# A change to a kernel

A Trainium2 kernel in raw Bass for eight cores. Each change is traced through the code before it is run; then its result is given, and at the end why.

## The inputs

From the reference program:

~~~python
D_MODEL = 1024
BATCH = 1
SEQ = 1024
DEPTH = 1
N_MEM = 256
MEM_HEADS = 4
MEM_HEAD_DIM = D_MODEL // MEM_HEADS
HEAD_DIM = 64
SWA_HEADS = D_MODEL // HEAD_DIM
SWA_KV_HEADS = 4
WINDOW = 128
BLOCK = 128
REL_BUCKETS = 32
REL_MAX_DIST = 128
CONV_WIDTH = D_MODEL
CONV_K = 3
D_FF = 2816
EPS = 1e-6
NEG_INF = -1e30
POS_PAD = 1 << 30
Q_WIDTH = SWA_HEADS * HEAD_DIM
KV_WIDTH = SWA_KV_HEADS * HEAD_DIM
IN_WIDTHS = (Q_WIDTH, KV_WIDTH, KV_WIDTH, CONV_WIDTH, CONV_WIDTH, CONV_WIDTH, D_MODEL, D_MODEL)
IN_WIDTH = Q_WIDTH + 2 * KV_WIDTH + 3 * CONV_WIDTH + 2 * D_MODEL
kernel_name = "hybrid_gated_swa_shortconv_macaron"
_drawn_inputs = setup_inputs
def setup_inputs(seed: int = 0) -> dict:
    key = jax.random.key(seed)
    ks = jax.random.split(key, 24)
    f32 = jnp.float32
    def dense(k, shape, fan_in):
        return jax.random.normal(k, shape, f32) * (fan_in ** -0.5)
    def gain(k, shape):
        return 1.0 + 0.05 * jax.random.normal(k, shape, f32)
    L = DEPTH
    x = jax.random.normal(ks[0], (BATCH, SEQ, D_MODEL), f32)
    mem = jax.random.normal(ks[1], (BATCH, N_MEM, D_MODEL), f32)
    offsets = jax.random.randint(ks[2], (BATCH, 1), 0, 1024, dtype=jnp.int32)
    positions = offsets + jnp.arange(SEQ, dtype=jnp.int32)[None, :]
    return {
        "x": x,
        "mem": mem,
        "positions": positions,
        "rel_bias": 0.5 * jax.random.normal(ks[3], (REL_BUCKETS, SWA_HEADS), f32),
        "ffn1_norm": gain(ks[4], (L, D_MODEL)),
        "ffn1_w_gu": dense(ks[5], (L, D_MODEL, 2 * D_FF), D_MODEL),
        "ffn1_w_down": dense(ks[6], (L, D_FF, D_MODEL), D_FF),
        "mix_norm": gain(ks[7], (L, D_MODEL)),
        "w_in": dense(ks[8], (L, D_MODEL, IN_WIDTH), D_MODEL),
        "sinks": 0.5 * jax.random.normal(ks[9], (L, SWA_HEADS), f32),
        "conv_w": dense(ks[10], (L, CONV_K, CONV_WIDTH), CONV_K),
        "w_out": dense(ks[11], (L, D_MODEL, D_MODEL), D_MODEL),
        "xattn_norm": gain(ks[12], (L, D_MODEL)),
        "mem_norm": gain(ks[13], (L, D_MODEL)),
        "xattn_wq": dense(ks[14], (L, D_MODEL, D_MODEL), D_MODEL),
        "xattn_wkv": dense(ks[15], (L, D_MODEL, 2 * D_MODEL), D_MODEL),
        "xattn_wo": dense(ks[16], (L, D_MODEL, D_MODEL), D_MODEL),
        "ffn2_norm": gain(ks[17], (L, D_MODEL)),
        "ffn2_w_gu": dense(ks[18], (L, D_MODEL, 2 * D_FF), D_MODEL),
        "ffn2_w_down": dense(ks[19], (L, D_FF, D_MODEL), D_FF),
        "final_norm": gain(ks[20], (D_MODEL,)),
    }
def setup_inputs(seed=0):
    import zlib
    import numpy as np
    out = dict(_drawn_inputs(seed))
    spreads = {}
    factors = {'sinks': 8.0, 'xattn_norm': 8.0, 'mem_norm': 8.0, 'ffn2_norm': 3.254}
    for name, (base, spread) in spreads.items():
        noise = np.random.default_rng([zlib.crc32(name.encode()), seed]).standard_normal(out[name].shape)
        drawn = base * np.exp(spread * noise) if base else spread * noise
        out[name] = __import__('jax').numpy.asarray(drawn.astype(out[name].dtype))
    for name, factor in factors.items():
        out[name] = (out[name] * factor).astype(out[name].dtype)
    return out
~~~

## The kernel

This version passes the check below. Parts that the changes do not touch are left out, as marked.

~~~python
from contextlib import ExitStack
import numpy as np
import concourse.bass as bass
from concourse import mybir
F32, F32R, BF16, I32 = mybir.dt.float32, mybir.dt.float32r, mybir.dt.bfloat16, mybir.dt.int32
ALU, ACT, AX = mybir.AluOpType, mybir.ActivationFunctionType, mybir.AxisListType
CORES = 8
P = 128
D, S, F, M = 1024, 1024, 2816, 256
HALF = 512
DT, MT = D // P, M // P
HEADS, KVH, HD = 16, 4, 64
GROUP = HEADS // KVH
PAIRS = HEADS // 2
MEM_HEADS, MHD = 4, 256
BUCKETS, MAX_DIST, WINDOW = 32, 128, 128
EPS, MASKED = 1e-6, 1e30
POS_PAD, POS_HIGH = 1 << 30, 1 << 16
KEYS = 2 * P
TAPS = 3
CONV_TOK = P + TAPS - 1
BLOCK = 1024
FC = 256
CHUNKS = F // FC
BIAS_ROUNDS = 8
MEM_AT = 6
KPR = KEYS // 4 // BIAS_ROUNDS
RAW, SPLIT = 8, 6
WARM_UP = 15
def stream():
    def ffn(n):
        for c in range(CHUNKS):
            yield ("gu", n, c), 4
            if c >= 2:
                yield ("down", n, c - 2), 2
        yield ("down", n, CHUNKS - 2), 2
        yield ("down", n, CHUNKS - 1), 2
# ... lines 38 to 55 left out
    for c in range(2):
        yield ("mv", c), 4
    for c in range(2):
        yield ("xo", c), 4
    yield from ffn(1)
FIRST, END = {}, {}
BLOCKS = 0
for _step, _n in stream():
    FIRST[_step] = BLOCKS
    BLOCKS += _n
    END[_step] = BLOCKS
HALVED = 4
XT_PARTS = (0, 1, 2, 4, 6, DT)
CONSTS = (5 * DT, 4 * HEADS, 2, DT * TAPS, HEADS)
AT_GAINS, AT_TABLE, AT_LIMITS, AT_CONV, AT_SINKS, CONST_COLS = (sum(CONSTS[:n]) for n in range(len(CONSTS) + 1))
SLOTS = DT + 12
SCORE_SLOT = (1, 2, 4, 5, 7, 8, 10, 11)
TURN_SLOT = tuple(s + 2 for s in SCORE_SLOT)
VALUE_SLOT = tuple(s + 3 for s in SCORE_SLOT)
CONV_TURN_SLOT = 14
GATES = ("b0", "b1", "ga0", "gc0", "ga1", "gc1")
GATE_BANK = {name: 4 + n % 3 for n, name in enumerate(GATES)}
MK_BANK = (6, 7, 6, 7, 6, 7, 6, 7)
GAIN_MEM = 4
AHEAD_PAIRS = [FIRST[("down", 1, c)] // 2 for c in (1, 4, 7)]
AHEAD_AT = [FIRST[("mv", 0)] + n for n in (10, 14, 18)]
RING = [m for m in range(BLOCKS // 2) if m not in AHEAD_PAIRS]
def slot_end(i):
    return END[("cu", i)] if i < DT else FIRST[("b0",)] + 2 * (i - DT + 1)
MEM_AFTER = FIRST[("gu", 0, MEM_AT - 2)]
def hs(h):
    return slice(h * HALF, (h + 1) * HALF)
def tok(t):
    return slice(t * P, (t + 1) * P)
def build(nc, x, xT, mem, memT, weights, consts, places, final_gain, out):
    with ExitStack() as ctx:
        def sb(name, shape, dt=F32):
            return ctx.enter_context(nc.sbuf_tensor(name, shape, dt))
        def sem(name):
            return ctx.enter_context(nc.semaphore(name))
        def overlay(*groups):
            size = lambda g: sum(int(np.prod(s[1:])) * (2 if d == BF16 else 4) for _, s, d in g)
            found, biggest = [], max(groups, key=size)
            for g in groups:
                if g is not biggest:
                    with ExitStack() as inner:
                        found += [inner.enter_context(nc.sbuf_tensor(*t)) for t in g]
            found += [ctx.enter_context(nc.sbuf_tensor(*t)) for t in biggest]
            byname = {t.name: t for t in found}
            return [byname[n] for g in groups for n, _, _ in g]
        raw = sb("raw", [P, RAW, BLOCK])
        wsp = sb("wsp", [P, SPLIT, 2, BLOCK], F32R)
        xs = sb("xs", [P, 2, D])
        hT = sb("hT", [P, 2, DT, 2 * P], F32R)
        memhT, gfin, result = overlay([("memhT", [P, 2, DT, M], F32R)],
                                      [("gfin", [P, D], F32), ("result", [P, D], F32)])
        kmT, ipos, ihigh, ilow, fhigh, flow, dhigh, dlow, wrap, mask, near = overlay(
            [("kmT", [P, DT, M], F32)],
            [("ipos", [P, 3 * P + 3], I32), ("ihigh", [P, 3 * P + 3], I32), ("ilow", [P, 3 * P + 3], I32),
             ("fhigh", [P, 3 * P + 3], F32), ("flow", [P, 3 * P + 3], F32), ("dhigh", [P, 2 * KEYS], F32),
             ("dlow", [P, 2 * KEYS], F32), ("wrap", [P, 2 * KEYS], F32), ("mask", [P, KEYS], F32),
             ("near", [P, KEYS], BF16)])
        bias, vm = overlay([("bias", [P, HEADS, KEYS + 1], F32)], [("vm", [P, MT, D], F32)])
        (sil, act, actT, early, memx, memtok, hot, inrange, rep,
         qtok, att, qT, pt, xqT, kz, vv, cv, ktok, gc, rbc, cuw, cuv, ahead_pad, ahead) = overlay(
            [("sil", [P, 2, 2, FC], F32), ("act", [P, 2, 2, FC], F32), ("actT", [P, 2, 2, 2 * FC], F32R),
             ("early", [P, DT, 2 * P], F32), ("memx", [P, DT, M], F32), ("memtok", [P, MT, D], F32),
             ("hot", [P, KPR, P], F32R), ("inrange", [P, KPR * P], BF16), ("rep", [P, 2, KPR * P], BF16)],
            [("qtok", [P, D], F32), ("att", [P, 2, HALF], F32), ("qT", [P, 2, DT, P], F32R),
             ("pt", [P, 2, 4 * P], F32), ("xqT", [P, DT, P], F32),
             ("kz", [P, 2, 2, 2, KEYS], F32R), ("vv", [P, 2, KVH * HD], F32), ("cv", [P, DT, P], F32),
             ("ktok", [P, 2, KVH * HD], F32), ("gc", [P, HALF], F32),
             ("rbc", [P, 2 * P], F32), ("cuw", [P, 2, 2, CONV_TOK], F32), ("cuv", [P, 2, CONV_TOK], F32)],
            [("ahead_pad", [P, 2 * D + 2 * DT * P + 16 * P], F32), ("ahead", [P, 2 * len(AHEAD_PAIRS), BLOCK], F32)])
        junk = sb("junk", [P, D], BF16)
        held = sb("held", [P, CONST_COLS])
        ident = sb("ident", [P, P])
        ones = sb("ones", [P, P])
        diag = sb("diag", [P, 2, P])
        epst = sb("epst", [P, 1])
        tabs = sb("tabs", [P, 2, 4 * HEADS], F32R)
        ss = sb("ss", [P, 2])
        rstd = sb("rstd", [P, 6, 2])
        qscale = sb("qscale", [P, 2])
        nmx = sb("nmx", [P, HEADS])
        rsum = sb("rsum", [P, HEADS])
        rden = sb("rden", [P, HEADS])
        cnmx = sb("cnmx", [P, MEM_HEADS])
        crsum = sb("crsum", [P, MEM_HEADS])
        crden = sb("crden", [P, MEM_HEADS])
        bank = [ctx.enter_context(nc.psum_tensor(f"bank{n}", [P, HALF], F32))[:, :] for n in range(8)]
        rel_dram = nc.dram_tensor("rel_dram", (KEYS, P), BF16)
        raw_in = [sem(f"raw_in{n}") for n in range(RAW // 2)]
        half_in = [sem(f"half_in{k}") for k in range(2)]
        first_in = {n: sem(f"first_in{n}") for n in range(1, HALVED)}
        xT_in = [sem(f"xT_in{n}") for n in range(len(XT_PARTS) - 1)]
        half_high, half_low = sem("half_high"), sem("half_low")
        ahead_in = [sem(f"ahead_in{n}") for n in range(len(AHEAD_PAIRS))]
        high_made = sem("high_made")
        low_made = sem("low_made")
        block_done = sem("block_done")
# ... lines 157 to 176 left out
        k_made, v_made = sem("k_made"), sem("v_made")
        q_made, q_turned, qT_high, qT_low = sem("q_made"), sem("q_turned"), sem("qT_high"), sem("qT_low")
        k_turned, kz_zero, kz_high, kz_low = sem("k_turned"), sem("kz_zero"), sem("kz_high"), sem("kz_low")
        qk_done, scored, maxed, exp_done = sem("qk_done"), sem("scored"), sem("maxed"), sem("exp_done")
        p_turned, pt_made, pv_done = sem("p_turned"), sem("pt_made"), sem("pv_done")
        rden_made, values_out = sem("rden_made"), sem("values_out")
        cu_summed, cu_multiplied, rbc_squared = sem("cu_summed"), sem("cu_multiplied"), sem("rbc_squared")
        cu_high, cu_made, tap0, tap1, conv_made, conv_turned = (
            sem(n) for n in ("cu_high", "cu_made", "tap0", "tap1", "conv_made", "conv_turned"))
        gate_made = {g: sem(f"{g}_made") for g in GATES}
        bconv, att_scaled, att_gated, conv_gated, merged = (
            sem(n) for n in ("bconv", "att_scaled", "att_gated", "conv_gated", "merged"))
        m_turned, mT_high, mT_low = sem("m_turned"), sem("mT_high"), sem("mT_low")
        xq_made, xq_turned, xqT_made = (sem(n) for n in ("xq_made", "xq_turned", "xqT_made"))
        xqk_done, xmaxed, xexp_done, xrden, xnormed = (
            sem(n) for n in ("xqk_done", "xmaxed", "xexp_done", "xrden", "xnormed"))
        xp_turned, xpt_made, xpv_done, oT_high, oT_low = (
            sem(n) for n in ("xp_turned", "xpt_made", "xpv_done", "oT_high", "oT_low"))
        half_squares, gained = sem("half_squares"), [sem("gained0"), sem("gained1")]
        scaled_out = [sem("scaled_out0"), sem("scaled_out1")]
        sx = att[:, :, :].rearrange("p e (h k) -> p (e h) k", h=2)
        bg = qtok[:, :].rearrange("p (e n) -> p e n", e=2)
        ga = ktok[:, :, :].rearrange("p t n -> p (t n)")
        px = pt
        gn = held[:, AT_GAINS:AT_TABLE].rearrange("p (n c) -> p n c", n=5)
        tab, lim = held[:, AT_TABLE:AT_LIMITS], held[:, AT_LIMITS:AT_CONV]
        cw = held[:, AT_CONV:AT_SINKS].rearrange("p (c n) -> p c n", n=TAPS)
        snk = held[:, AT_SINKS:CONST_COLS]
        def come(n):
            if n // 2 in AHEAD_PAIRS:
                return ahead[:, 2 * AHEAD_PAIRS.index(n // 2) + n % 2, :]
            return raw[:, (2 * RING.index(n // 2) + n % 2) % RAW, :]
        def lows(n):
            return low_made, n + 1
        def tiles_of(f):
            return (0, 1) if f == 0 else (1,)
        def per_tile(f, c, i):
            return 2 * c + i + 1 if f == 0 else 2 * CHUNKS + c + 1
        def chunk(f, c):
            return CHUNKS * f + c + 1
        def gu_bank(f, c, i):
            if f == 0:
                return bank[i] if c == 1 else bank[4 + i]
            return bank[6 + c % 2]
        def acc_bank(f, i, half):
            return bank[2 * i + half]
        def turn_bank(f):
            return bank[6] if f == 0 else bank[2]
        def residual_bank(stage, i, half):
            return (acc_bank(0, i, half), bank[half], bank[half], acc_bank(1, i, half))[stage]
        ADDED = (0, 4, 6, 8)
        def channel(norm, kt):
            return DT * norm + kt + 1
        def values_of(s):
            return (bank[7][:, 0:4 * HD].rearrange("p (j g d) -> p j g d", j=2, g=2),
                    att[:, s // 2, :].rearrange("p (g j d) -> p j g d", g=2, j=GROUP)[:, s % 2 * 2:s % 2 * 2 + 2])
        def cu_bank(n):
            return bank[(6, 4, 5)[n % 3]]
        def x_bank(p):
            return bank[(4, 5, 2, 3)[p]]
        def tok_cols(norm):
            return slice(0, 2 * P) if norm < 2 else slice(P, 2 * P)
        block = ctx.enter_context(nc.Block())
        @block.sync
        def _(sp):
            def fetch(k):
                if k >= RAW // 2:
                    sp.wait_ge(*lows(2 * RING[k - RAW // 2] + 1))
                slot = 2 * k % RAW
                sp.dma_start(raw[:, slot:slot + 2, :].rearrange("p a n -> p (a n)"), weights[RING[k], :, :]
                             ).then_inc(raw_in[k % (RAW // 2)], 16)
            def fetch_ahead(k):
                sp.wait_ge(block_done, END[("mk", 5)])
                sp.dma_start(ahead[:, 2 * k:2 * k + 2, :].rearrange("p a n -> p (a n)"), weights[AHEAD_PAIRS[k], :, :]
                             ).then_inc(ahead_in[k], 16)
            def fetch_xT(n):
                part = slice(XT_PARTS[n], XT_PARTS[n + 1])
                sp.dma_start(early[:, part, :], xT[:, part, :]).then_inc(xT_in[n], 16)
            for k in range(2):
                fetch_xT(k)
                sp.dma_start(raw[:, 0, hs(k)], weights[0, :, hs(k)]).then_inc(half_in[k], 16)
            for n in range(1, HALVED):
                fetch_xT(n + 1)
                sp.dma_start(raw[:, n, :], weights[n // 2, :, n % 2 * BLOCK:(n % 2 + 1) * BLOCK]
                             ).then_inc(first_in[n], 16)
            for k, m in list(enumerate(RING))[HALVED // 2:]:
# ... lines 263 to 267 left out
                if 2 * m == FIRST[("gu", 1, 4)]:
                    sp.wait_ge(block_done, END[("mv", 1)])
                    sp.dma_start(gfin[:, :], bass.AP(final_gain.tensor, 0, [[0, P], [1, D]])).then_inc(gfin_in, 16)
            sp.wait_ge(scaled_out[0], 1)
            sp.dma_start(out[:, hs(0)], result[:, hs(0)]).then_inc(out_done, 16)
            sp.wait_ge(out_done, 32)
        @block.gpsimd
        def _(pool):
            def distances(r):
                for g in range(4):
                    pool.dma_start(rep[32 * g:32 * g + 32, r % 2, :],
                                   bass.AP(rel_dram, (g * KEYS // 4 + r * KPR) * P, [[0, 32], [1, KPR * P]])
                                   ).then_inc(rep_in[r % 2], 16)
# ... lines 281 to 285 left out
            pool.wait_ge(high_made, 2)
            pool.dma_start(ipos[:, :], places).then_inc(pos_in, 16)
            pool.wait_ge(const_in, 16)
            pool.tensor_scalar(tabs[:, 0, :], tab, 1.0, 0.0, ALU.mult, ALU.add).then_inc(tab_high, 1)
# ... lines 290 to 293 left out
            pool.dma_start(bass.AP(rel_dram, 0, [[P, P], [P * P, 2], [1, P]]),
                           near[:, :].rearrange("p (a q) -> p a q", a=2)).then_inc(rel_out, 16)
            pool.wait_ge(rel_out, 16)
            for r in range(2):
                distances(r)
            pool.wait_ge(high_made, MEM_AFTER)
            pool.dma_start(memtok[:, :, :], mem).then_inc(mem_in, 16)
            pool.dma_start(memx[:, :, :], memT).then_inc(mem_in, 16)
            for r in range(2, BIAS_ROUNDS):
                pool.wait_ge(hot_made, r - 1)
                distances(r)
            pool.wait_ge(block_done, END[("down", 0, CHUNKS - 1)])
            pool.memset(kz[:, :, :, :, :].bitcast(F32), 0.0).then_inc(kz_zero, 1)
            for i in range(DT):
                if i == 0:
                    pool.wait_ge(rbc_made, 2)
                    pool.tensor_tensor(rbc[:, :], rbc[:, :], rbc[:, :], ALU.mult).then_inc(rbc_squared, 1)
                    pool.wait_ge(rbc_squared, 1)
                pool.wait_ge(cu_summed, 2 * i + 2)
                if i >= 2:
                    pool.wait_ge(conv_made, i - 1)
                pool.tensor_tensor(cuv[:, i % 2, :], cuw[:, i % 2, 0, :], cuw[:, i % 2, 1, :], ALU.mult
                                   ).then_inc(cu_multiplied, 1)
                pool.wait_ge(cu_multiplied, i + 1)
                pool.tensor_tensor(cuv[:, i % 2, :], cuv[:, i % 2, :], rbc[:, 2 * P - CONV_TOK:], ALU.mult
                                   ).then_inc(cu_made, 1)
            for e in range(2):
                pool.wait_ge(gate_made[f"ga{e}"], 1)
                pool.wait_ge(att_scaled, e + 1)
                pool.tensor_tensor(att[:, e, :], att[:, e, :], ga, ALU.mult).then_inc(att_gated, 1)
            pool.wait_ge(gfin_in, 16)
            pool.wait_ge(x_added, ADDED[3] + 1)
            pool.tensor_tensor(result[:, hs(0)], xs[:, 1, hs(0)], gfin[:, hs(0)], ALU.mult).then_inc(gained[0], 1)
        @block.tensor
        def _(pe):
            def three(o, lhs, rhs, start, stop):
                pe.matmul(o, lhs[0], rhs[0], start=start, stop=False)
                pe.matmul(o, lhs[0], rhs[1], start=False, stop=False)
                return pe.matmul(o, lhs[1], rhs[0], start=False, stop=stop)
            def parts(n, a, b):
                return [wsp[:, n % SPLIT, part, a:b] for part in range(2)]
            def both(src, kt, cols):
                return [src[:, part, kt, cols] for part in range(2)]
            def rows(step, blocks, outs, tokens, source, norm=None):
                for b in blocks:
                    n = FIRST[step] + b
                    if n >= HALVED:
                        pe.wait_ge(*lows(n))
                    for k in range(2):
                        kt = 2 * b + k
                        if n < HALVED:
                            pe.wait_ge(*((half_low, n + 1), lows(n))[k])
                        if norm is not None:
                            pe.wait_ge(h_low, channel(norm, kt))
                        for o, cols in zip(outs, tokens):
                            ins = three(o, both(source, kt, cols), parts(n, k * HALF, (k + 1) * HALF),
                                        kt == 0, kt == DT - 1)
                    ins.then_inc(block_done, 1)
            def columns(n, o, source, cols):
                pe.wait_ge(*lows(n))
                for kt in range(DT):
                    ins = three(o, parts(n, kt * P, (kt + 1) * P), both(source, kt, cols), kt == 0, kt == DT - 1)
                ins.then_inc(block_done, 1)
            def conv_columns(n, o):
                pe.wait_ge(*lows(FIRST[("cu", 0)] + n))
                conv_tokens = slice(2 * P - CONV_TOK, 2 * P)
                for kt in range(DT):
                    w_high, w_low = parts(FIRST[("cu", 0)] + n, kt * P, (kt + 1) * P)
                    pe.matmul(o[:, 0:2 * CONV_TOK], w_high, hT[:, :, kt, conv_tokens], start=kt == 0, stop=False)
                    ins = pe.matmul(o[:, 0:CONV_TOK], w_low, hT[:, 0, kt, conv_tokens], start=False, stop=kt == DT - 1)
                ins.then_inc(block_done, 1)
            def gate_up(f, c, after_first_block):
                tiles = tiles_of(f)
                if f == 0 and c >= 2:
                    pe.wait_ge(act_made, per_tile(f, c - 1 - (c == 2), 1))
                if f == 1 and c >= 2:
                    pe.wait_ge(act_made, per_tile(f, c - 2, 0))
                for b in range(4):
                    rows(("gu", f, c), (b,), [gu_bank(f, c, i) for i in range(len(tiles))],
                         [tok(t) for t in tiles], hT, norm=3 * f if c == 0 else None)
                    if b == 0:
                        after_first_block()
            def turn_act(f, c):
                tiles = tiles_of(f)
                W = len(tiles) * P
                pe.wait_ge(act_made, per_tile(f, c, len(tiles) - 1))
                if c >= 1:
                    pe.wait_ge(actT_low, chunk(f, c) - 1)
# ... lines 382 to 388 left out
            def down(f, c):
                tiles = tiles_of(f)
                W = len(tiles) * P
                pe.wait_ge(actT_low, chunk(f, c))
                def product(k, half):
                    n = FIRST[("down", f, c)] + k
                    pe.wait_ge(*lows(n))
                    for i in range(len(tiles)):
                        ins = three(acc_bank(f, i, half),
                                    [actT[:, c % 2, part, k * W + i * P:k * W + (i + 1) * P] for part in range(2)],
                                    parts(n, half * HALF, (half + 1) * HALF), c == 0 and k == 0,
                                    c == CHUNKS - 1 and k == 1)
                    return ins
                if c < CHUNKS - 1:
                    for k in range(2):
                        product(k, 0)
                        product(k, 1).then_inc(block_done, 1)
                else:
                    product(0, 0)
                    product(1, 0).then_inc(half_summed, 1)
                    product(0, 1).then_inc(block_done, 1)
                    product(1, 1).then_inc(block_done, 1)
            def bias_round(r, s):
                pe.wait_ge(hot_made, r + 1)
                if (r, s) != (0, 0):
                    pe.wait_ge(bias_made, 2 * r + s)
                else:
                    pe.wait_ge(tab_ready, 1)
                for k in range(KPR // 2):
                    ins = pe.matmul(bank[7][:, k * 8 * HEADS:(k + 1) * 8 * HEADS], hot[:, s * KPR // 2 + k, :],
                                    tabs[:, :, :].rearrange("p a n -> p (a n)"), start=True, stop=True)
                ins.then_inc(bias_mm, 1)
            def spread(use, o):
                pe.wait_ge(diag_made, 2 * use + 2)
                for t in range(2):
                    ins = pe.matmul(o[:, tok(t)], ones[:, :], diag[:, t, :], start=True, stop=True)
                ins.then_inc(rbc_mm, 1)
            def turn_x(stage, p, o):
                tiles = (0, 1) if stage == 1 else (1,)
                W = len(tiles) * P
                for k in range(2):
                    for i, t in enumerate(tiles):
                        kt = 2 * p + k
                        ins = pe.transpose(o[:, k * W + i * P:k * W + (i + 1) * P], xs[:, t, kt * P:(kt + 1) * P],
                                           ident[:, :])
                ins.then_inc(x_turned, 1)
            def memory_keys(j):
                if j >= 2:
                    pe.wait_ge(mk_made, j - 1)
                columns(FIRST[("mk", j)], bank[MK_BANK[j]][:, 0:M], memhT, slice(0, M))
# ... lines 439 to 484 left out
            def turn_q(c, o):
                pe.wait_ge(q_made, c + 1)
                for k in range(4):
                    ins = pe.transpose(o[:, k * P:(k + 1) * P], qtok[:, (4 * c + k) * P:(4 * c + k + 1) * P], ident[:, :])
                ins.then_inc(q_turned, 1)
            turn_q(0, bank[5])
            def scores(j):
                if j % 4 == 0:
                    pe.wait_ge(qT_low, j // 4 + 1)
                if j == 0:
                    pe.wait_ge(kz_low, 2)
                if j < 2:
                    pe.wait_ge(v_made, 2)
                else:
                    pe.wait_ge(scored, j - 1)
                three(bank[j % 2][:, :], both(qT, j, slice(0, P)),
                      [kz[:, part, j // 4, :, :].rearrange("p g k -> p (g k)") for part in range(2)],
                      True, True).then_inc(qk_done, 1)
            def turn_weights(j):
                pe.wait_ge(exp_done, j + 1)
                if j >= 2:
                    pe.wait_ge(pt_made, j - 1)
                for g in range(2):
                    for t in range(2):
                        ins = pe.transpose(bank[2 + j % 2][:, (2 * g + t) * P:(2 * g + t + 1) * P],
                                           bias[:, pair_head(j, g), tok(t)], ident[:, :])
                ins.then_inc(p_turned, 1)
            def values(j):
                pe.wait_ge(pt_made, j + 1)
                if j == 0:
# ... lines 515 to 524 left out
            for i in range(SLOTS):
# ... lines 526 to 553 left out
                if i == CONV_TURN_SLOT:
                    pe.wait_ge(scored, PAIRS)
                    for e in range(2):
                        pe.wait_ge(conv_made, 4 * e + 4)
# ... lines 558 to 560 left out
            def turn_merged(e):
                pe.wait_ge(merged, e + 1)
                for k in range(4):
                    ins = pe.transpose(bank[2 + e][:, k * P:(k + 1) * P], att[:, e, k * P:(k + 1) * P], ident[:, :])
                ins.then_inc(m_turned, 1)
            pe.wait_ge(values_out, PAIRS // 2)
            pe.wait_ge(pt_made, PAIRS)
            memory_keys(3)
            turn_merged(0)
# ... lines 570 to 588 left out
            def turn_xq(c):
                pe.wait_ge(xq_made, c + 1)
                for k in range(4):
                    ins = pe.transpose(bank[2 + c][:, k * P:(k + 1) * P], qtok[:, (4 * c + k) * P:(4 * c + k + 1) * P],
                                       ident[:, :])
                ins.then_inc(xq_turned, 1)
            def cross_scores(pr):
                pe.wait_ge(xqT_made, pr + 1)
                if pr == 0:
                    pe.wait_ge(mk_made, 8)
                for h in (2 * pr, 2 * pr + 1):
                    for k in range(2):
                        ins = pe.matmul(bank[pr][:, h % 2 * M:(h % 2 + 1) * M], xqT[:, 2 * h + k, :], kmT[:, 2 * h + k, :],
                                        start=k == 0, stop=k == 1)
                ins.then_inc(xqk_done, 1)
            def turn_cross(pr):
                for h in (2 * pr, 2 * pr + 1):
                    pe.wait_ge(xnormed, h + 1)
                    for m in range(MT):
                        at = (h % 2 * MT + m) * P
                        ins = pe.transpose(bank[2 + pr][:, at:at + P], sx[:, h, m * P:(m + 1) * P], ident[:, :])
                ins.then_inc(xp_turned, 1)
            def cross_values(pr):
                pe.wait_ge(xpt_made, pr + 1)
                pe.wait_ge(mv_made, 2 * pr + 2)
                for h in (2 * pr, 2 * pr + 1):
                    for d in range(2):
                        at = (h % 2 * 2 + d) * P
                        for m in range(MT):
                            ins = pe.matmul(bank[6 + pr][:, at:at + P], vm[:, m, (2 * h + d) * P:(2 * h + d + 1) * P],
                                            px[:, pr, (h % 2 * MT + m) * P:(h % 2 * MT + m + 1) * P],
                                            start=m == 0, stop=m == 1)
                ins.then_inc(xpv_done, 1)
            turn_xq(0)
            v_rows = lambda c, blocks: rows(("mv", c), blocks, [bank[6 - 2 * c], bank[7 - 2 * c]],
# ... lines 624 to 639 left out
            def turn_half(half):
                pe.wait_ge(x_added, ADDED[2] + half + 1)
                for p in (2 * half, 2 * half + 1):
                    turn_x(3, p, x_bank(p))
# ... lines 644 to 653 left out
        def _(e):
            emitted = 0
            def keep(upto):
                nonlocal emitted
                for n in range(emitted, min(upto, BLOCKS)):
                    if n // 2 in AHEAD_PAIRS:
                        e.wait_ge(ahead_in[AHEAD_PAIRS.index(n // 2)], 16)
                    else:
                        turn, slot = divmod(RING.index(n // 2), RAW // 2)
                        e.wait_ge(raw_in[slot], 16 * (turn + (2 * slot >= HALVED)))
                    if n >= SPLIT:
                        e.wait_ge(block_done, n - SPLIT + 1)
                    e.activation(wsp[:, n % SPLIT, 0, :], come(n), ACT.Copy).then_inc(high_made, 1)
                emitted = max(emitted, upto)
            def after(end):
                keep(end + SPLIT - 1)
                e.wait_ge(block_done, end)
            def high(norm, kt, source):
                e.activation(hT[:, 0, kt, tok_cols(norm)], source, ACT.Copy, scale=gn[:, norm, kt:kt + 1]
                             ).then_inc(h_high, 1)
            def square_root(tiles, row, source, first):
                for n, t in enumerate(tiles):
                    if first + n:
                        e.wait_ge(squared, first + n)
                    e.activation(junk[:, :], source[:, t, :], ACT.Square, accum_out=ss[:, t:t + 1]).then_inc(squared, 1)
                e.wait_ge(squared, first + len(tiles))
                e.wait_ge(eps_made, 1)
                e.activation(rstd[:, row, tiles[0]:tiles[-1] + 1], ss[:, tiles[0]:tiles[-1] + 1], ACT.Sqrt,
                             bias=epst[:, 0:1], scale=1.0 / D).then_inc(rooted, 1)
            def high_turned(stage, p, o):
                W = 2 * P if stage == 1 else P
                e.wait_ge(x_turned, 4 * (stage - 1) + p + 1)
                for k in range(2):
                    high(stage, 2 * p + k, o[:, k * W:(k + 1) * W])
            def mk_evac(j):
                after(END[("mk", j)])
                e.activation(kmT[:, j, :], bank[MK_BANK[j]][:, 0:M], ACT.Copy).then_inc(mk_made, 1)
            e.dma_start(held[:, :], consts).then_inc(const_in, 16)
            e.wait_ge(made_consts, 2)
            e.activation(junk[:, 0:1], ones[:, 0:1], ACT.Copy)
            e.wait_ge(const_in, 16)
            for kt in range(2 * HALVED):
                n, k = divmod(kt, 2)
                if kt in XT_PARTS:
                    e.wait_ge(xT_in[XT_PARTS.index(kt)], 16)
                high(0, kt, early[:, kt, :])
                if n == 0:
# ... lines 701 to 708 left out
            def ffn(f):
                tiles = tiles_of(f)
                def actT_high_of(c):
                    e.wait_ge(act_turned, chunk(f, c))
                    e.activation(actT[:, c % 2, 0, 0:len(tiles) * 2 * P], turn_bank(f)[:, 0:len(tiles) * 2 * P], ACT.Copy
                                 ).then_inc(actT_high, 1)
                for c in range(CHUNKS):
                    after(END[("gu", f, c)])
                    if c == 0:
                        e.wait_ge(rstd_made, 1 if f == 0 else 5)
                    for i, t in enumerate(tiles):
                        e.activation(sil[:, c % 2, i, :], gu_bank(f, c, i)[:, 0:FC], ACT.Silu,
                                     scale=rstd[:, 3 if f else 0, t:t + 1]).then_inc(silu_done, 1)
                    if c >= 1:
                        actT_high_of(c - 1)
# ... lines 724 to 753 left out
            def q_evac(c):
                after(END[("q", c)])
                e.wait_ge(qscale_made, 1)
                e.activation(qtok[:, hs(c)], bank[2 + c][:, :], ACT.Copy, scale=qscale[:, 0:1]).then_inc(q_made, 1)
            def qT_high_of(c, o):
                e.wait_ge(q_turned, c + 1)
                e.activation(qT[:, 0, 4 * c:4 * c + 4, :].rearrange("p a q -> p (a q)"), o[:, :], ACT.Copy
                             ).then_inc(qT_high, 1)
# ... lines 762 to 770 left out
            def exponents(j):
                e.wait_ge(maxed, j + 1)
                for g in range(2):
                    h = pair_head(j, g)
                    ins = e.activation(bias[:, h, :], bias[:, h, :], ACT.Exp, bias=nmx[:, h:h + 1],
                                       accum_out=rsum[:, h:h + 1])
                ins.then_inc(exp_done, 1)
            def pt_of(j):
                e.wait_ge(p_turned, j + 1)
                if j >= 2:
                    e.wait_ge(pv_done, j - 1)
                e.activation(pt[:, j % 2, :], bank[2 + j % 2][:, :], ACT.Copy).then_inc(pt_made, 1)
            def gate_evac(name):
                dst = bg[:, int(name[1]), :] if name[0] == "b" else (ga if name[:2] == "ga" else gc[:, :])
                if name == "ga1":
                    e.wait_ge(att_gated, 1)
                if name == "gc1":
                    e.wait_ge(conv_gated, 1)
                e.activation(dst, bank[GATE_BANK[name]][:, :], ACT.Copy if name[0] == "b" else ACT.Sigmoid,
                             scale=rstd[:, 1, 1:2]).then_inc(gate_made[name], 1)
            def conv_high(n):
                if n >= 4:
                    e.wait_ge(cu_multiplied, n // 2 - 1)
                e.activation(cuw[:, n // 2 % 2, n % 2, :], cu_bank(n)[:, 0:CONV_TOK], ACT.Copy).then_inc(cu_high, 1)
            def value_out(s):
                e.wait_ge(pv_done, 2 * s + 2)
                sums, dst = values_of(s)
                e.activation(dst, sums, ACT.Copy).then_inc(values_out, 1)
# ... lines 799 to 820 left out
            def mT_high_of(h):
                e.wait_ge(m_turned, h + 1)
                e.activation(qT[:, 0, 4 * h:4 * h + 4, :].rearrange("p a q -> p (a q)"), bank[2 + h][:, :], ACT.Copy
                             ).then_inc(mT_high, 1)
# ... lines 825 to 837 left out
            def xq_evac(c):
                after(END[("xq", c)])
                e.wait_ge(qscale_made, 2)
                e.activation(qtok[:, hs(c)], bank[c][:, :], ACT.Copy, scale=qscale[:, 1:2]).then_inc(xq_made, 1)
            def xqT_of(c):
                e.wait_ge(xq_turned, c + 1)
                e.activation(xqT[:, 4 * c:4 * c + 4, :].rearrange("p a q -> p (a q)"), bank[2 + c][:, :], ACT.Copy
                             ).then_inc(xqT_made, 1)
            def v_evac(c):
                after(END[("mv", c)])
                for m in range(MT):
                    e.activation(vm[:, m, hs(c)], bank[6 - 2 * c + m][:, :], ACT.Copy).then_inc(mv_made, 1)
            def cross_exponents(pr):
                for h in (2 * pr, 2 * pr + 1):
                    e.wait_ge(xmaxed, pr + 1)
                    e.activation(sx[:, h, :], bank[pr][:, h % 2 * M:(h % 2 + 1) * M], ACT.Exp,
                                 bias=cnmx[:, h:h + 1], accum_out=crsum[:, h:h + 1]).then_inc(xexp_done, 1)
            def xpt_of(pr):
                e.wait_ge(xp_turned, pr + 1)
                e.activation(px[:, pr, :], bank[2 + pr][:, :], ACT.Copy).then_inc(xpt_made, 1)
            def oT_high_of(pr):
                e.wait_ge(xpv_done, pr + 1)
                e.activation(hT[:, 0, 4 * pr:4 * pr + 4, 0:P], bank[6 + pr][:, :].rearrange("p (a q) -> p a q", a=4),
                             ACT.Copy).then_inc(oT_high, 1)
# ... lines 862 to 887 left out
            e.wait_ge(half_squares, 1)
            e.activation(rstd[:, 5, 1:2], ss[:, 1:2], ACT.Sqrt, bias=rstd[:, 5, 0:1], scale=1.0 / D).then_inc(rooted, 1)
            e.wait_ge(rstd_made, 6)
            e.wait_ge(gained[1], 1)
            e.activation(result[:, hs(1)], result[:, hs(1)], ACT.Copy, scale=rstd[:, 5, 1:2]).then_inc(scaled_out[1], 1)
            e.wait_ge(scaled_out[1], 1)
            e.dma_start(out[:, hs(1)], result[:, hs(1)]).then_inc(out_done, 16)
        @block.vector
        def _(e):
            emitted = 0
            def keep(upto):
                nonlocal emitted
                for n in range(emitted, min(upto, BLOCKS)):
                    e.wait_ge(high_made, n + 1)
                    e.tensor_tensor(wsp[:, n % SPLIT, 1, :], come(n),
                                    wsp[:, n % SPLIT, 0, :].bitcast(F32), ALU.subtract).then_inc(low_made, 1)
                emitted = max(emitted, upto)
            def after(end):
                keep(end + SPLIT - 2)
                e.wait_ge(block_done, end)
            def low(norm, kt, source):
                e.wait_ge(h_high, channel(norm, kt))
                cols = tok_cols(norm)
                e.scalar_tensor_tensor(out=hT[:, 1, kt, cols], in0=source, scalar=gn[:, norm, kt:kt + 1],
                                       in1=hT[:, 0, kt, cols].bitcast(F32), op0=ALU.mult, op1=ALU.subtract
                                       ).then_inc(h_low, 1)
            def reciprocal(row, tiles, n):
                e.wait_ge(rooted, n)
                part = rstd[:, row, tiles[0]:tiles[-1] + 1]
                e.reciprocal(part, part).then_inc(rstd_made, 1)
                e.wait_ge(rstd_made, n)
            def diagonal(row):
                for t in range(2):
                    e.tensor_scalar(diag[:, t, :], ident[:, :], rstd[:, row, t:t + 1], 1.0, ALU.mult, ALU.mult
                                    ).then_inc(diag_made, 1)
            def low_turned(stage, p, o):
                W = 2 * P if stage == 1 else P
                e.wait_ge(h_high, channel(stage, 2 * p + 1))
                for k in range(2):
                    low(stage, 2 * p + k, o[:, k * W:(k + 1) * W])
            def minus(dst, source, high):
                return e.tensor_tensor(dst, source, high.bitcast(F32), ALU.subtract)
            def add_residual(stage, half, scale):
                tiles = (0, 1) if stage == 0 else (1,)
                for i, t in enumerate(tiles):
                    e.scalar_tensor_tensor(out=xs[:, t, hs(half)], in0=residual_bank(stage, i, half)[:, :], scalar=scale,
                                           in1=xs[:, t, hs(half)], op0=ALU.mult, op1=ALU.add).then_inc(x_added, 1)
            def mk_keep(j):
                keep(END[("mk", j)] + SPLIT - 2)
# ... lines 937 to 947 left out
                def step(*made):
                    nonlocal steps
                    for ins in made:
                        ins.then_inc(pos_step, 1)
                    steps += len(made)
                    e.wait_ge(pos_step, steps)
# ... lines 954 to 976 left out
            def one_hot(r):
                e.wait_ge(rep_in[r % 2], 64 * (r // 2 + 1))
                if r == 0:
                    e.wait_ge(const_in, 16)
                e.tensor_scalar(inrange[:, :], rep[:, r % 2, :], lim[:, 0:1], 1.0, ALU.is_ge, ALU.mult).then_inc(in_range, 1)
                e.wait_ge(in_range, r + 1)
                if r >= 1:
                    e.wait_ge(bias_mm, 2 * r)
                e.scalar_tensor_tensor(out=hot[:, :, :].rearrange("p k q -> p (k q)"), in0=rep[:, r % 2, :],
                                       scalar=lim[:, 1:2], in1=inrange[:, :], op0=ALU.is_lt, op1=ALU.mult
                                       ).then_inc(hot_made, 1)
            def bias_evac(r, s):
                n, keys = KPR // 2, slice(r * KPR + s * KPR // 2, r * KPR + (s + 1) * KPR // 2)
                e.wait_ge(bias_mm, 2 * r + s + 1)
                dst = bias[:, :, 0:KEYS].rearrange("p h (g k) -> p k g h", g=4)[:, keys]
                hidden = (mask[:, :].rearrange("p (g k a) -> p k g a", g=4, a=1)[:, keys]
                          .to_broadcast([P, n, 4, HEADS]))
                parts = bank[7][:, :].rearrange("p (k part g h) -> p part k g h", k=n, part=2, g=4)
                e.tensor_tensor(dst, parts[:, 0], hidden, ALU.add).then_inc(bias_masked, 1)
                e.wait_ge(bias_masked, 2 * r + s + 1)
                e.tensor_tensor(dst, parts[:, 1], dst, ALU.add).then_inc(bias_made, 1)
            def memory_scale():
                reciprocal(4, (0, 1), 2)
                diagonal(4)
            def memory_apply():
                e.wait_ge(rbc_mm, 1)
                e.tensor_copy(dlow[:, 0:M], turn_bank(0)[:, 0:M]).then_inc(rbc_made, 1)
                e.wait_ge(rbc_made, 1)
                for kt in range(DT):
                    if kt in (3, 6):
                        keep(END[("down", 0, MEM_AT - 2)] + SPLIT - 2 + kt // 3)
                    e.scalar_tensor_tensor(out=memx[:, kt, :], in0=memx[:, kt, :], scalar=gn[:, GAIN_MEM, kt:kt + 1],
                                           in1=dlow[:, 0:M], op0=ALU.mult, op1=ALU.mult).then_inc(mem_scaled, 1)
            def ffn(f):
                tiles = tiles_of(f)
                def actT_low_of(c):
                    e.wait_ge(actT_high, chunk(f, c))
                    W = len(tiles) * 2 * P
                    minus(actT[:, c % 2, 1, 0:W], turn_bank(f)[:, 0:W], actT[:, c % 2, 0, 0:W]).then_inc(actT_low, 1)
# ... lines 1016 to 1074 left out
            def qT_low_of(c, o, made, count):
                e.wait_ge(made, count)
                return minus(qT[:, 1, 4 * c:4 * c + 4, :].rearrange("p a q -> p (a q)"), o[:, :],
                             qT[:, 0, 4 * c:4 * c + 4, :].rearrange("p a q -> p (a q)"))
            qT_low_of(0, bank[5], qT_high, 1).then_inc(qT_low, 1)
            def score(j):
                h0, h1 = pair_head(j, 0), pair_head(j, 1)
                heads = slice(h0, h1 + 1, h1 - h0)
                e.wait_ge(qk_done, j + 1)
                e.tensor_tensor(bias[:, heads, 0:KEYS], bank[j % 2][:, :].rearrange("p (g k) -> p g k", g=2),
                                bias[:, heads, 0:KEYS], ALU.add).then_inc(scored, 1)
                e.wait_ge(scored, j + 1)
                if j == 0:
                    e.wait_ge(sink_set, 1)
                e.tensor_reduce(nmx[:, heads], bias[:, heads, :], AX.X, ALU.max, negate=True).then_inc(maxed, 1)
            def conv_sum(n):
                e.wait_ge(cu_high, n + 1)
                dst = cuw[:, n // 2 % 2, n % 2, :]
                e.tensor_tensor(dst, cu_bank(n)[:, CONV_TOK:2 * CONV_TOK], dst, ALU.add).then_inc(cu_summed, 1)
            def conv_taps(i):
                e.wait_ge(tap0, i + 1)
                for n, made in ((1, tap1), (2, conv_made)):
                    if n == 2:
                        e.wait_ge(tap1, i + 1)
                    e.scalar_tensor_tensor(out=cv[:, i, :], in0=cuv[:, i % 2, n:n + P], scalar=cw[:, i, n:n + 1],
                                           in1=cv[:, i, :], op0=ALU.mult, op1=ALU.add).then_inc(made, 1)
            def attention_scale(h):
                last = 4 * h + 4
                e.wait_ge(exp_done, last)
                e.reciprocal(rden[:, 8 * h:8 * h + 8], rsum[:, 8 * h:8 * h + 8]).then_inc(rden_made, 1)
                e.wait_ge(rden_made, h + 1)
                e.wait_ge(values_out, 2 * h + 2)
                e.tensor_tensor(att[:, h, :].rearrange("p (h d) -> p h d", d=HD),
                                att[:, h, :].rearrange("p (h d) -> p h d", d=HD),
                                rden[:, 8 * h:8 * h + 8].rearrange("p (h a) -> p h a", a=1).to_broadcast([P, 8, HD]),
                                ALU.mult).then_inc(att_scaled, 1)
            def gated_conv(h):
                e.wait_ge(gate_made[f"b{h}"], 1)
                e.wait_ge(conv_turned, h + 1)
                e.tensor_tensor(bg[:, h, :], bank[h][:, :], bg[:, h, :], ALU.mult).then_inc(bconv, 1)
            def merge(h):
                e.wait_ge(gate_made[f"gc{h}"], 1)
                e.wait_ge(bconv, h + 1)
                e.tensor_tensor(bg[:, h, :], bg[:, h, :], gc[:, :], ALU.mult).then_inc(conv_gated, 1)
                e.wait_ge(conv_gated, h + 1)
                e.wait_ge(att_gated, h + 1)
                e.tensor_tensor(att[:, h, :], att[:, h, :], bg[:, h, :], ALU.add).then_inc(merged, 1)
# ... lines 1122 to 1160 left out
            def cross_max(pr):
                e.wait_ge(xqk_done, pr + 1)
                e.tensor_reduce(cnmx[:, 2 * pr:2 * pr + 2], bank[pr][:, :].rearrange("p (h k) -> p h k", h=2), AX.X,
                                ALU.max, negate=True).then_inc(xmaxed, 1)
            def cross_normalise(h):
                e.wait_ge(xexp_done, h + 1)
                e.reciprocal(crden[:, h:h + 1], crsum[:, h:h + 1]).then_inc(xrden, 1)
                e.wait_ge(xrden, h + 1)
                e.tensor_scalar(sx[:, h, :], sx[:, h, :], crden[:, h:h + 1], 1.0, ALU.mult, ALU.mult).then_inc(xnormed, 1)
# ... lines 1170 to 1201 left out
def pair_head(j, g):
    return 2 * (j // GROUP) * GROUP + g * GROUP + j % GROUP
STARTS = list(range(16)) + [int(np.ceil(16 * (MAX_DIST / 16) ** (n / 16) - 1e-9)) for n in range(16)]
def weight_blocks(w):
    def moving(m):
        return m.reshape(DT // 2, 2, P, HALF).transpose(0, 2, 1, 3).reshape(-1, P, BLOCK)
    def still(m):
        return m.reshape(DT, P, P).transpose(1, 0, 2).reshape(1, P, BLOCK)
    at = np.cumsum([0, D, KVH * HD, KVH * HD, D, D, D, D, D])
    q, k, v, c, b, u, ga, gc = (w["w_in"][0][:, at[n]:at[n + 1]] for n in range(8))
# ... lines 1212 to 1236 left out
def launch_arrays(x, mem, positions, rel_bias, ffn1_norm, mix_norm, sinks, conv_w, xattn_norm, mem_norm, ffn2_norm,
                  final_norm, **w):
    def channels(a):
        return a.reshape(a.shape[0], DT, P).transpose(2, 1, 0)
    def tokens(a):
        return a.reshape(-1, P, D).transpose(1, 0, 2)
# ... lines 1243 to 1248 left out
    same = {
# ... lines 1250 to 1252 left out
        "consts": np.concatenate([gains.reshape(P, -1), table.reshape(P, -1), np.tile(limits, (4, 1)),
                                  channels(conv_w[0]).reshape(P, -1), np.tile(sinks.reshape(1, -1), (P, 1))], 1),
# ... lines 1255 to 1257 left out
    for c in range(CORES):
        near = xp[c * P:(c + 2) * P]
        pos_q, pos_k = pp[(c + 1) * P:(c + 2) * P], pp[c * P:(c + 2) * P]
        places = np.concatenate([np.tile(pos_q, (P, 1)), np.tile(pos_k, (P, 1)), pos_q.reshape(P, 1),
                                 pos_k.reshape(2, P).T], 1)
        yield {"x": tokens(near), "xT": channels(near), **same, "places": places}
INPUTS = ("x", "xT", "mem", "memT", "weights", "consts", "places", "final_gain")
def kernel(**inputs):
    from concourse.bass_utils import run_bass_kernel_spmd
    maps = [{f"in_{n}": np.ascontiguousarray(a) for n, a in arrays.items()}
            for arrays in launch_arrays(**{k: np.asarray(v) for k, v in inputs.items()})]
    nc = bass.Bass("TRN2", target_bir_lowering=False)
    args = [nc.dram_tensor(f"in_{n}", maps[0][f"in_{n}"].shape, mybir.dt.from_np(maps[0][f"in_{n}"].dtype),
                           kind="ExternalInput").ap() for n in INPUTS]
    out = nc.dram_tensor("out", (P, D), F32, kind="ExternalOutput").ap()
    build(nc, *args, out)
    results = run_bass_kernel_spmd(nc, maps, core_ids=list(range(CORES))).results
    return np.concatenate([np.asarray(r["out"]) for r in results], 0)[None]
~~~

## The check

Each version is built for the chip and then run in the instruction-level simulator with its race detector on. The run must end, and the outputs must be finite and agree with the reference within bounds. A version can fail by a data race, a semaphore race, a deadlock, NaN or inf, wrong values, a read of memory that it has not written, or a refusal by the build. The simulator fills memory that was never written with NaN and refuses most reads of bytes that still belong to an earlier tile.

## Change 1, to the kernel above

~~~diff
--- before.py
+++ after.py
@@ -77,8 +77,10 @@
 GATE_BANK = {name: 4 + n % 3 for n, name in enumerate(GATES)}
 MK_BANK = (6, 7, 6, 7, 6, 7, 6, 7)
 GAIN_MEM = 4
-AHEAD_PAIRS = [FIRST[("down", 1, c)] // 2 for c in (1, 4, 7)]
-AHEAD_AT = [FIRST[("mv", 0)] + n for n in (10, 14, 18)]
+HOMES = ("bias", "keys", "memory", "values", "weights")
+AHEAD_PAIRS = [FIRST[("down", 1, c)] // 2 for c in (1, 4, 7)] + [
+    FIRST[("gu", 1, 0)] // 2 + 1, FIRST[("gu", 1, 1)] // 2 + 1] + [FIRST[("down", 1, c)] // 2 for c in (0, 2, 3)]
+AHEAD_AT = [FIRST[("mv", 0)] + n for n in (10, 14, 16)]
 RING = [m for m in range(BLOCKS // 2) if m not in AHEAD_PAIRS]
 def slot_end(i):
     return END[("cu", i)] if i < DT else FIRST[("b0",)] + 2 * (i - DT + 1)
@@ -107,17 +109,20 @@
         wsp = sb("wsp", [P, SPLIT, 2, BLOCK], F32R)
         xs = sb("xs", [P, 2, D])
         hT = sb("hT", [P, 2, DT, 2 * P], F32R)
-        memhT, gfin, result = overlay([("memhT", [P, 2, DT, M], F32R)],
-                                      [("gfin", [P, D], F32), ("result", [P, D], F32)])
-        kmT, ipos, ihigh, ilow, fhigh, flow, dhigh, dlow, wrap, mask, near = overlay(
-            [("kmT", [P, DT, M], F32)],
+        memhT, gfin, result, ahead_memory = overlay([("memhT", [P, 2, DT, M], F32R)],
+                                                    [("gfin", [P, D], F32), ("result", [P, D], F32),
+                                                     ("ahead_memory", [P, 2, BLOCK], F32)])
+        kmT, ahead_keys, ipos, ihigh, ilow, fhigh, flow, dhigh, dlow, wrap, mask, near = overlay(
+            [("kmT", [P, DT, M], F32)], [("ahead_keys", [P, 2, BLOCK], F32)],
             [("ipos", [P, 3 * P + 3], I32), ("ihigh", [P, 3 * P + 3], I32), ("ilow", [P, 3 * P + 3], I32),
              ("fhigh", [P, 3 * P + 3], F32), ("flow", [P, 3 * P + 3], F32), ("dhigh", [P, 2 * KEYS], F32),
              ("dlow", [P, 2 * KEYS], F32), ("wrap", [P, 2 * KEYS], F32), ("mask", [P, KEYS], F32),
              ("near", [P, KEYS], BF16)])
-        bias, vm = overlay([("bias", [P, HEADS, KEYS + 1], F32)], [("vm", [P, MT, D], F32)])
+        bias, vm, ahead_bias, ahead_values = overlay(
+            [("bias", [P, HEADS, KEYS + 1], F32)], [("vm", [P, MT, D], F32), ("ahead_bias", [P, 2, BLOCK], F32)],
+            [("ahead_values", [P, 2, BLOCK], F32)])
         (sil, act, actT, early, memx, memtok, hot, inrange, rep,
-         qtok, att, qT, pt, xqT, kz, vv, cv, ktok, gc, rbc, cuw, cuv, ahead_pad, ahead) = overlay(
+         qtok, att, qT, pt, xqT, kz, vv, cv, ktok, gc, rbc, cuw, cuv, ahead_pad, ahead_weights, ahead) = overlay(
             [("sil", [P, 2, 2, FC], F32), ("act", [P, 2, 2, FC], F32), ("actT", [P, 2, 2, 2 * FC], F32R),
              ("early", [P, DT, 2 * P], F32), ("memx", [P, DT, M], F32), ("memtok", [P, MT, D], F32),
              ("hot", [P, KPR, P], F32R), ("inrange", [P, KPR * P], BF16), ("rep", [P, 2, KPR * P], BF16)],
@@ -126,7 +131,8 @@
              ("kz", [P, 2, 2, 2, KEYS], F32R), ("vv", [P, 2, KVH * HD], F32), ("cv", [P, DT, P], F32),
              ("ktok", [P, 2, KVH * HD], F32), ("gc", [P, HALF], F32),
              ("rbc", [P, 2 * P], F32), ("cuw", [P, 2, 2, CONV_TOK], F32), ("cuv", [P, 2, CONV_TOK], F32)],
-            [("ahead_pad", [P, 2 * D + 2 * DT * P + 16 * P], F32), ("ahead", [P, 2 * len(AHEAD_PAIRS), BLOCK], F32)])
+            [("ahead_pad", [P, 2 * D + DT * P + 8 * P], F32), ("ahead_weights", [P, 2, BLOCK], F32),
+             ("ahead", [P, 6, BLOCK], F32)])
         junk = sb("junk", [P, D], BF16)
         held = sb("held", [P, CONST_COLS])
         ident = sb("ident", [P, P])
@@ -198,13 +204,16 @@
         bg = qtok[:, :].rearrange("p (e n) -> p e n", e=2)
         ga = ktok[:, :, :].rearrange("p t n -> p (t n)")
         px = pt
+        home = {"bias": ahead_bias, "keys": ahead_keys, "memory": ahead_memory, "values": ahead_values,
+                "weights": ahead_weights}
         gn = held[:, AT_GAINS:AT_TABLE].rearrange("p (n c) -> p n c", n=5)
         tab, lim = held[:, AT_TABLE:AT_LIMITS], held[:, AT_LIMITS:AT_CONV]
         cw = held[:, AT_CONV:AT_SINKS].rearrange("p (c n) -> p c n", n=TAPS)
         snk = held[:, AT_SINKS:CONST_COLS]
         def come(n):
             if n // 2 in AHEAD_PAIRS:
-                return ahead[:, 2 * AHEAD_PAIRS.index(n // 2) + n % 2, :]
+                k = AHEAD_PAIRS.index(n // 2)
+                return ahead[:, 2 * k + n % 2, :] if k < 3 else home[HOMES[k - 3]][:, n % 2, :]
             return raw[:, (2 * RING.index(n // 2) + n % 2) % RAW, :]
         def lows(n):
             return low_made, n + 1
@@ -321,6 +330,19 @@
                 pool.wait_ge(gate_made[f"ga{e}"], 1)
                 pool.wait_ge(att_scaled, e + 1)
                 pool.tensor_tensor(att[:, e, :], att[:, e, :], ga, ALU.mult).then_inc(att_gated, 1)
+            def fetch_home(name):
+                k = 3 + HOMES.index(name)
+                pool.dma_start(home[name][:, :, :].rearrange("p a n -> p (a n)"), weights[AHEAD_PAIRS[k], :, :]
+                               ).then_inc(ahead_in[k], 16)
+            pool.wait_ge(p_turned, PAIRS)
+            fetch_home("bias")
+            pool.wait_ge(xqk_done, 2)
+            fetch_home("keys")
+            pool.wait_ge(block_done, END[("mv", 1)])
+            fetch_home("memory")
+            pool.wait_ge(xpv_done, 2)
+            fetch_home("values")
+            fetch_home("weights")
             pool.wait_ge(gfin_in, 16)
             pool.wait_ge(x_added, ADDED[3] + 1)
             pool.tensor_tensor(result[:, hs(0)], xs[:, 1, hs(0)], gfin[:, hs(0)], ALU.mult).then_inc(gained[0], 1)
~~~

### Trace

1. The diff, in order.
 - `AHEAD_PAIRS` grows from 3 to 8. Index 3 is pair 1 of `gu(1,0)`, 4 is pair 1 of `gu(1,1)`, and 5, 6, 7 are `down(1,0)`, `down(1,2)`, `down(1,3)`. `AHEAD_AT` goes from (10, 14, 18) to (10, 14, 16). `RING` loses five pairs and `ahead_in` gains five semaphores.
 - The `memhT` overlay gains `ahead_memory`, the `kmT` overlay gains `ahead_keys`, and the `bias` overlay gains `ahead_bias` and `ahead_values`.
 - The big overlay gets a shorter `ahead_pad`, a new `ahead_weights`, and `ahead` with a literal 6 blocks.
 - `home` and `come(n)` route pairs 3 to 7 to the new buffers.
 - Pool gets five DMAs, with waits on `p_turned`, `xqk_done`, `block_done` and `xpv_done`.

2. Names and space. Each overlay returns tensors in group order, and the unpacked names follow that order in all four calls.
 - Memory: `memhT` is 2*8*256*4 = 16384 bytes; the other group is 4096 + 4096 + 8192 = 16384. It fits exactly, with `ahead_memory` at 8192..16384.
 - Keys: the `ipos` group is 5*1548 + 3*2048 + 1024 + 512 = 15420 and stays the biggest; `ahead_keys` is at 0..8192, as is `kmT`.
 - Bias: `bias` is 16*257*4 = 16448; `vm` plus `ahead_bias` is 16384. `ahead_bias` is at 8192..16384, and `ahead_values` is at 0..8192 on `vm`.
 - Big overlay: `ahead_pad` is (2048 + 1024 + 1024)*4 = 16384, `ahead_weights` is at 16384..24576, `ahead` at 24576..49152. The old pad was 6144*4 = 24576, so `ahead` has not moved. The first group is 51200 and still the biggest. No total grows.

3. Does `come(n)` name the bytes that the DMA fills? For k = 3 to 7, `home[HOMES[k - 3]]` gives bias, keys, memory, values, weights. `fetch_home` uses `k = 3 + HOMES.index(name)`, loads `weights[AHEAD_PAIRS[k]]` and increments `ahead_in[k]`. ACT waits for 16 on that same index, and the DVE read follows `high_made`. Each semaphore has one DMA, so its 16 has one meaning. For k < 3, `2 * k + n % 2` reaches 5, inside the 6 blocks. The maps agree.

4. `ahead_bias` against `bias`. Bytes 8192 up hold the end of head 7 and heads 8 to 15. Could a score or exponent still be touching them? Pool waits for `p_turned` 8. `turn_weights(7)` gives the eighth increment after the last transpose that reads `bias`, and it waits for `exp_done` 8; `exponents` waits for `maxed`, after `scored`. The Trainium skill states that matmuls complete in program order and that an increment on the engine instruction fires at completion, so all eight turns are over. ACT's later `vm` writes lie in bytes 0..8192, disjoint from this DMA.

5. `ahead_keys` against `kmT`. The readers are `cross_scores(0)` and `(1)`, giving `xqk_done` 2, and they wait for `mk_made` 8, so the ACT writes come before too. Beneath lie `ipos` to `flow` and the first part of `dhigh`, which `kmT` already overlaid, so their users are behind the `kmT` writes. `dlow` starts beyond the buffer.

6. `ahead_memory` against the low part of `memhT`. Until now `gfin` and `result` covered only the high part, bytes 0..8192, so this half is newly reused. Is the low part read after `mv`? `three` reads `lhs[1]` and `rhs[1]` in the memory products, all issued by `mk` and `mv` blocks. Pool waits for `block_done` at `END[("mv", 1)]`, and block n also waits for `lows(n)` in stream order, so the last `mv` block is behind every `mk` block. The low writes must precede the PE reads. `gfin` arrives separately in bytes 0..4096; no overlap.

7. `ahead_values` and `ahead_weights`. `vm` is read last by `cross_values(1)`, whose increment makes `xpv_done` 2; its writes are behind `mv_made`. For the weights home, the second group is `qtok` 0..4096, `att` 4096..8192, `qT` 8192..16384, `pt` 16384..20480, `xqT` 20480..24576, then `kz`. So the buffer covers `pt` (alias `px`) and `xqT`. `px` is read by `cross_values`, ended by `xpv_done` 2. `xqT` is read by `cross_scores`, earlier on PE, and its ACT writes are behind `xqT_made`. In the first group `sil`, `act`, `actT` fill 0..16384 and `early` is exactly 16384..24576. Does the second FFN write in it? It uses only the first three, so the weights survive until read; `early` ended with the first norm.

8. The ring. First trips: `RING[0]` and `RING[1]` are pairs 0 and 1, below every removed pair, so `HALVED` and `16 * (turn + (2 * slot >= HALVED))` hold. Middle: `fetch(k)` waits for `lows(2 * RING[k - 4] + 1)`, the true previous occupant of that slot, because reader and writer both use the same `RING`. Around `gu(1,0)` the ring skips pair 1; the previous occupant is only further back in blocks. Last: the removed pairs lie before the later downs, and the tail is regular. Two DMAs on one `raw_in` are never in flight together, since the low of the old occupant follows its arrival.

9. `AHEAD_AT`. `mv` is 8 blocks and `xo` 8, so offset 16 is `gu(1,0)` pair 0, still in `RING`; the old offset 18 is now a home pair and would never be met by a ring walk. Offsets 10 and 14 are in `xo`. The code using them is left out, but all three values name ring pairs. `fetch_ahead(2)` now issues one pair earlier, over `gc`, `rbc`, `cuw`, `cuv`. Its wait on `END[("mk", 5)]` is unchanged, and sync has passed a low deep in `mv`/`xo`, after DVE's merges and PE's turning of them. Ordered.

10. Can the homes deadlock? Pool reaches them after `att_gated` 2; `p_turned` 8 needs nothing more from Pool. ACT runs only a few blocks ahead of PE: at the end of `xo` it wants blocks up to `gu(1,1)` block 1, so only the bias home, released long before. The keys home is wanted at `gu(1,1)` block 2, while `xqk_done` 2 came before `xo`. `down(1,0)` comes after three `gu` chunks, far beyond `mv(1)`. `down(1,2)` and `down(1,3)` come after `xpv_done` 2, which `xo` needs through `oT_high`. Pool's final multiply waits behind waits that are all met by then.

11. Legality. The DMAs are HBM to SBUF, F32 to F32, 128 partitions of 8192 contiguous bytes, issued from Pool; no PSUM operand. Five more semaphores: the printed lists are roughly 80 and a 20-line block is unseen; the Trainium skill gives the 256 on the core, of which some are reserved, so an overflow is not suggested.

12. Weighing. No fault has followed from the printed lines. The riskiest access is the `ahead_weights` DMA over `px` and `xqT`, closed by `pool.wait_ge(xpv_done, 2)` after the last `cross_values`. Next is the newly reused low half of `memhT`, closed by the `END[("mv", 1)]` wait. The residual risk is in omitted lines around `AHEAD_AT`. The forecast is a pass.

Verdict before the run: it passes the check (chance of passing: 89 in 100).

### Result

The version passed the check.

## Why change 1 passed

A near version deadlocked:

~~~text
DeadlockException: Deadlock detected!
simulate(): machine quiescent with 5 timeline(s) still parked — deadlock:
  Core 0: ACT is stuck at I-4406 (EventSemaphore, just before kernel.py:688): ahead_in2 (Sem118) is 0 and must be >= 16. Nothing found on this core adds to it.
  Core 0: PE is stuck at I-3278 (EventSemaphore, just before kernel.py:352): low_made (Sem125) is 212 and must be >= 213. DVE I-5473 (TensorTensor, kernel.py:924) would add 1, but comes 1 instruction after I-5472, where DVE is stuck; 11 more instructions would add to it.
[cut]
~~~

From that version to this one:

~~~diff
--- before.py
+++ after.py
@@ -81,5 +81,5 @@
 AHEAD_PAIRS = [FIRST[("down", 1, c)] // 2 for c in (1, 4, 7)] + [
     FIRST[("gu", 1, 0)] // 2 + 1, FIRST[("gu", 1, 1)] // 2 + 1] + [FIRST[("down", 1, c)] // 2 for c in (0, 2, 3)]
-AHEAD_AT = [FIRST[("mv", 0)] + n for n in (10, 14, 18)]
+AHEAD_AT = [FIRST[("mv", 0)] + n for n in (10, 14, 16)]
 RING = [m for m in range(BLOCKS // 2) if m not in AHEAD_PAIRS]
 def slot_end(i):
~~~

The place most exposed was the trigger for `fetch_ahead(2)`. Sync walks `RING`, and the omitted body of that loop evidently issues the ahead fetches at the blocks in `AHEAD_AT`. From `FIRST[("mv", 0)]`, `mv` takes offsets 0 to 7 and `xo` 8 to 15. Offset 16 is therefore pair 0 of `gu(1,0)`, and 18 is pair 1. The change puts `FIRST[("gu", 1, 0)] // 2 + 1` in `AHEAD_PAIRS`, so `RING` no longer holds that pair.

The near version differs only in 18 against 16. Its walk never meets 18, and `fetch_ahead(2)` is never issued. The message says so: `ahead_in2` is 0 and "Nothing found on this core adds to it".

The numbers agree. `low_made` stands at 212, and DVE's next instruction plus 11 more would bring it to 224. After `down(1,7)` the stream holds `gu(1,10)` (4) and three downs (6), so `down(1,7)` starts at 224 - 10 - 2 = 212. That is the first block of `AHEAD_PAIRS[2]`, and PE needs `low_made` 213. With 16, a pair still in `RING`, the fetch is issued. The rule comes from the code: a trigger compared during a walk must be an element of that walk. The homes are kept by their waits, such as `xpv_done` 2 before `weights`.

The trace in hindsight. Step 9 decided it: it placed offset 16 in pair 0 of `gu(1,0)` and saw that the old 18 "would never be met by a ring walk", which the near run confirms. It rested on the left-out lines that compare `AHEAD_AT`; the message supports that reading. The pass also settles step 11's doubt about the semaphore count at the build, and step 10's about homes blocking ACT in the simulator. The overlay reuse in steps 4 to 7 was reported free of races there; a chip run is not run.

To carry over. When items are taken out of a list that a loop walks, check that every constant that triggers an action inside that loop still names an item left in the list; otherwise a DMA may never be issued and its waiter hangs.
